# A change to a kernel

A Trainium2 kernel in raw Bass. Each change is traced through the code before it is run; then its result is given, and at the end why.

## The inputs

From the reference program:

~~~python
D_MODEL = 2048
BATCH = 1
SEQ = 256
DEPTH = 2
GRID_W = 64
CTX_LEN = 256
HEAD_DIM = 128
BLOCK = 128
ROPE_THETA = 10000.0
EPS = 1e-6
NEG_INF = -1e30
A_HEADS = 8
A_KV_HEADS = 2
A_GROUP = A_HEADS // A_KV_HEADS
WINDOW = 128
A_WIDTH = A_HEADS * HEAD_DIM
A_KV = A_KV_HEADS * HEAD_DIM
B_WIDTH = 1024
HYENA_ORDER = 2
HYENA_BANDS = 16
HYENA_EMB = 1 + 2 * HYENA_BANDS
HYENA_HID = 64
SHORT_CONV = 3
DECAY_TARGET = 1e-2
DECAY_MAX = abs(math.log(DECAY_TARGET)) / 0.3
DECAY_MIN = abs(math.log(DECAY_TARGET)) / 1.5
C_HEADS = 8
C_KV_HEADS = 2
C_GROUP = C_HEADS // C_KV_HEADS
C_WIDTH = C_HEADS * HEAD_DIM
C_KV = C_KV_HEADS * HEAD_DIM
M_HEADS = 8
Q_LORA = 512
KV_LORA = 256
NOPE_DIM = 128
ROPE_DIM = 64
V_DIM = 128
QK_DIM = NOPE_DIM + ROPE_DIM
M_WIDTH = M_HEADS * V_DIM
BRANCH = A_WIDTH + B_WIDTH
EVEN_SPLIT = (A_WIDTH, A_KV, A_KV, 3 * B_WIDTH, BRANCH)
ODD_SPLIT = (C_WIDTH, C_KV, C_KV, Q_LORA, KV_LORA, ROPE_DIM, BRANCH)
EVEN_IN = sum(EVEN_SPLIT)
~~~

The reference program's inputs, by name, type and shape:

~~~text
x: float32 [1, 256, 2048]
c: float32 [1, 2048]
ctx: float32 [1, 256, 2048]
c_ctx: float32 [2048]
ada_w: float32 [2, 2048, 6144]
ada_b: float32 [2, 6144]
norm_g: float32 [2, 2048]
w_out: float32 [2, 2048, 2048]
ev_w_in: float32 [1, 2048, 6656]
ev_qn_g: float32 [1, 128]
ev_kn_g: float32 [1, 128]
ev_sink: float32 [1, 8]
ev_conv_w: float32 [1, 3, 3072]
ev_conv_b: float32 [1, 3072]
hy_w1: float32 [1, 33, 64]
hy_b1: float32 [1, 64]
hy_f1: float32 [1, 64]
hy_w2: float32 [1, 64, 64]
hy_b2: float32 [1, 64]
hy_f2: float32 [1, 64]
hy_w3: float32 [1, 64, 4096]
hy_bias: float32 [1, 2, 1024]
od_w_in: float32 [1, 2048, 4416]
od_qn_g: float32 [1, 128]
od_kn_g: float32 [1, 128]
od_cq_g: float32 [1, 512]
od_ckv_g: float32 [1, 256]
od_wuq: float32 [1, 512, 1536]
od_wukv: float32 [1, 256, 2048]
od_mq_g: float32 [1, 192]
od_mk_g: float32 [1, 192]
~~~

## The kernel

This version passes the check below. Parts that the changes do not touch are left out, as marked.

~~~python
from contextlib import ExitStack
import numpy as np
import concourse.bass as bass
from concourse import mybir
ACT = mybir.ActivationFunctionType
ALU = mybir.AluOpType
AX = mybir.AxisListType
F32 = mybir.dt.float32
F32R = mybir.dt.float32r
P = 128
D = 2048
SEQ = 256
CTX = 256
T = SEQ + CTX
KT = D // P
# ... lines 16 to 55 left out
            "od_kr": np.ascontiguousarray(odd[:, 2304:2368].reshape(KT, P, 64).transpose(1, 0, 2)).reshape(P, KT * 64)}
def token_columns(a):
    h = np.concatenate([a["x"][0], a["ctx"][0]], axis=0)
    return {"hT": np.ascontiguousarray(h.T.reshape(KT, P, T).transpose(1, 0, 2))}
def modulation_tiles(a):
    first = a["ada_w"][0][:, :2 * D].reshape(4, 4, P, 2, 4, 512)
    first = first.transpose(4, 3, 0, 2, 1, 5)[:, ::-1]
    rest = np.stack([a["ada_w"][layer][:, 1024 * n:1024 * (n + 1)].reshape(KT, P, 1024) for layer, n in ADA_CHUNKS])
    return {"ada_first": np.ascontiguousarray(first).reshape(ADA_PIECES, P, 2048), "ada_rest": rest}
IN_TILES = ("ev_w_in", "od_w_in", "w_out", "ada_w", "x", "ctx")
IN_ROWS = ("ada_b", "norm_g", "ev_conv_w", "ev_conv_b", "ev_qn_g", "ev_kn_g", "od_qn_g", "od_kn_g", "od_cq_g",
           "od_ckv_g", "od_mq_g", "od_mk_g", "c", "c_ctx", "hy_b1", "hy_f1", "hy_b2", "hy_f2", "hy_w1", "hy_w2", "pos")
def shape_constants():
    f32 = np.float32
    c = {}
    eye = np.eye(P, dtype=f32)
    batch = np.zeros((P, 240), f32)
    batch[:, 112:128] = 1.0
    pick = np.zeros((P, 8, P), f32)
    for j in range(8):
        pick[16 * j, j, :] = 1.0
    swap128 = np.zeros((P, P), f32)
    swap64 = np.zeros((P, P), f32)
    blocks64 = np.zeros((P, P), f32)
    for m in range(P):
        swap128[(m + 64) % P, m] = 1.0
        swap64[(m // 64) * 64 + (m % 64 + 32) % 64, m] = 1.0
        blocks64[(m // 64) * 64:(m // 64) * 64 + 64, m] = 1.0
    def rope(n_rot):
        rows = SEQ // GRID_W
        row = np.repeat(np.arange(rows), GRID_W).astype(f32)
        col = np.tile(np.arange(GRID_W), rows).astype(f32)
        n_freq = n_rot // 4
        inv = (f32(THETA) ** (-np.arange(n_freq, dtype=f32) / f32(n_freq))).astype(f32)
        ang = np.concatenate([row[:, None] * inv, col[:, None] * inv], axis=-1).astype(f32)
        cos, sin = np.cos(ang).T.astype(f32), np.sin(ang).T.astype(f32)
        cc, ss = np.concatenate([cos, cos]), np.concatenate([-sin, sin])
        reps = P // n_rot
        return np.tile(cc, (reps, 1)), np.tile(ss, (reps, 1))
    ch, sh = rope(HD)
    cr, sr = rope(64)
    q = np.arange(SEQ)
    bad = np.abs(q[:, None] - q[None, :]) > 128
    mask = np.where(bad, f32(NEG_INF), f32(0)).astype(f32).reshape(2, P, SEQ).transpose(1, 0, 2).reshape(P, 2 * SEQ)
    c["core"] = np.concatenate(
        [eye, np.ones((P, P), f32), batch, np.zeros((P, 16), f32), pick.reshape(P, -1), swap128, swap64, blocks64,
         ch, sh, cr, sr, mask], axis=1).astype(f32)
    L = SEQ
    t = np.arange(L)[:, None].astype(np.float64)
    theta = np.pi * (2 * np.arange(L)[None, :] + 1) / (2 * L)
    tau = np.arange(P)[:, None].astype(np.float64) - (L - 1) / 2
    def pairs(cos, sin):
        return np.stack([cos.reshape(-1, 2, P), sin.reshape(-1, 2, P)], axis=2).reshape(-1, 4, P)
    lag = pairs(np.cos(t * theta), np.sin(t * theta)).reshape(2, P, 4 * P).transpose(1, 0, 2)
    centred = pairs(np.cos(tau * theta), np.sin(tau * theta))
    c["lag"] = np.ascontiguousarray(lag.reshape(P, 2 * 4 * P)).astype(f32)
    c["fwd"] = np.ascontiguousarray(centred.reshape(P, 4 * P)).astype(f32)
    c["inv"] = np.ascontiguousarray(centred.transpose(2, 1, 0).reshape(P, 4 * P) / L).astype(f32)
    pos = np.arange(L, dtype=f32)
    tn = pos / f32(L - 1)
    bands = np.linspace(1e-4, BANDS - 1, BANDS, dtype=f32)
    ang = (f32(2.0 * np.pi / L) * pos[:, None] * bands[None, :]).astype(f32)
    z = np.concatenate([tn[:, None], np.cos(ang), -np.sin(ang)], axis=-1).astype(f32)
    c["pos"] = np.ascontiguousarray(z.T)
    lo, hi = abs(np.log(1e-2)) / 1.5, abs(np.log(1e-2)) / 0.3
    deltas = np.linspace(hi, lo, BW, dtype=f32)
# ... lines 122 to 128 stand in the diff
    b = Plan()
    base = 16512
    at = {}
    for region, size in (("U", 65536), ("HL", 32768), ("RAW", 16384), ("EX", 8192), ("ADA", 24576), ("S", 47104), ("C", 13824),
                         ("V", 4352)):
        at[region] = base
        base += size
    assert base <= 229368
    def put(name, region, offset, shape, dt=F32):
        t = nc.alloc_sbuf_tensor_at(name, shape, dt, offset=at[region] + offset)
        return t
    K = 1024
    b.xh = put("xh", "U", 0, [P, 2, KT, 256], F32R)
    b.xl = put("xl", "U", 32 * K, [P, 2, KT, 256], F32R)
    b.wh = put("wh", "HL", 0, [P, 2, D], F32R)
    b.wl = put("wl", "HL", 16 * K, [P, 2, D], F32R)
    b.raw = put("raw", "RAW", 0, [P, 2, D])
    b.ada_acc = put("ada_acc", "ADA", 0, [P, 2, 2, 1024])
    b.ada_w = put("ada_w", "ADA", 16 * K, [P, 2, 1024])
    b.core = put("core", "C", 0, [P, 3456])
    b.cols = put("cols", "V", 0, [P, 280])
    b.ada = put("ada", "V", 1120, [P, 2, 2, 48])
    b.gain = put("gain", "V", 1888, [P, 2, KT])
    b.cond = put("cond", "V", 2016, [P, KT, 2])
    b.sink = put("sink", "V", 2144, [P, HEADS])
    b.nsink = put("nsink", "V", 2176, [P, HEADS])
    b.small = put("small", "V", 2208, [P, 4])
    b.mx = put("mx", "V", 2240, [P, 2])
    b.nb = put("nb", "V", 2272, [P, 2])
    b.rowsum = put("rowsum", "V", 2304, [P, 2])
    b.es = put("es", "V", 2336, [P, 2])
    b.den = put("den", "V", 2368, [P, 2])
    b.rden = put("rden", "V", 2400, [P, 2])
    b.condt = put("condt", "V", 2432, [P, 32])
    b.ada_part = put("ada_part", "V", 3584, [P, 2, 32])
    b.quads = put("quads", "V", 3840, [P, 32])
    b.rows = put("rows", "U", 0, [P, 3, P])
    b.mlpw = put("mlpw", "U", 2 * K, [64, 384])
    b.zpos, b.w1, b.w2 = b.mlpw[0:33, 0:256], b.mlpw[0:33, 256:320], b.mlpw[:, 320:384]
    b.mlp0 = put("mlp0", "U", 4 * K, [64, 256])
    b.mlp1 = put("mlp1", "U", 5 * K, [64, 256])
    b.mlp3 = put("mlp3", "U", 6 * K, [64, 256])
    b.w3 = [put(f"w3_{o}", "U", (8 + 16 * o) * K, [P, BW]) for o in range(2)]
    b.xsq = [put(f"xsq{h}", "U", (16 + 32 * h) * K, [P, 4, T]) for h in range(2)]
    b.decay = put("decay", "U", 40 * K, [P, 2, BW])
    b.flt = put("flt", "U", 56 * K, [P, 4, 512])
    b.kstage = put("kstage", "HL", 0, [P, 2, 4, 512])
    b.flt_s = put("flt_s", "HL", 16 * K, [P, 2, 512])
    b.flt_d = put("flt_d", "HL", 20 * K, [P, 2, 512])
    b.flt_abs = put("flt_abs", "HL", 24 * K, [P, 4, 512])
    b.hybias = put("hybias", "C", 10 * K, [1, 512])
    b.lag = put("lag", "EX", 4 * K, [P, 2, 512])
    ring = [put(f"ada_ring{i}", "ADA", 8 * i * K, [P, 2048]) for i in range(3)] + [put("ada_ring3", "C", 2 * K, [P, 2048])]
    b.ada_ring = [r[:].rearrange("p (h k n) -> p h k n", h=2, k=2) for r in ring]
    b.ada_ring.append(put("ada_ring4", "U", 12 * K, [P, 2, 4096])[:, :, 0:1024].rearrange("p h (k n) -> p h k n", k=2))
    b.condw = put("condw", "S", 32 * K, [P, KT, 32])
    b.mlp2 = put("mlp2", "S", 34 * K, [P, 256])
    b.sabs = put("sabs", "S", 36 * K, [P, 512])
    b.arow = put("arow", "S", 38 * K, [P, 2, 512])
    b.sqrow = put("sqrow", "S", 42 * K, [P, 512])
    b.tap = put("tap", "S", 44 * K, [1, 512])
    b.inv_sum = put("inv_sum", "V", 3968, [P, 2, 8])
    b.hT = put("hT", "S", 0, [P, KT, T])
    b.nsq = put("nsq", "EX", 4 * K, [P, T])
    b.nsum = put("nsum", "EX", 6 * K, [P, T])
    b.nrs = put("nrs", "V", 4032, [P, 8])
    b.nri = put("nri", "V", 4064, [P, 4])
    b.ntmp = put("ntmp", "S", 36 * K, [P, 4, T])
    b.nu = put("nu", "EX", 0, [P, 2, T])
    b.cz = put("cz", "S", 0, [P, 2, T])
    b.cx1 = put("cx1", "S", 4 * K, [P, 2, T])
    b.cx2 = put("cx2", "S", 8 * K, [P, 2, T])
    b.ztok = put("ztok", "S", 12 * K, [P, 4, 256])
    b.spec = put("spec", "S", 16 * K, [P, 4, 2, 256])
    b.prod = put("prod", "S", 24 * K, [P, 2, 512])
    b.kf = put("kf", "S", 28 * K, [P, 2, 4, 256])
    b.fwd = put("fwd", "S", 36 * K, [P, 4, P])
    b.inv = put("inv", "S", 38 * K, [P, 4, P])
    b.fold = put("fold", "S", 40 * K, [P, 2, 2, 2, P])
    b.odd = put("odd", "S", 44 * K, [P, 2, 2, P])
    b.sq = put("sq", "S", 0, [P, 2, T])
    b.qk = [put(f"qk{kv}", "S", (4 + 10 * kv) * K, [P, 5, T]) for kv in range(KV)]
    b.rq = put("rq", "V", 2560, [P, GROUP, 4])
    b.qscale = put("qscale", "V", 2624, [P, KV, GROUP * 4])
    b.nqscale = put("nqscale", "V", 2752, [P, KV, GROUP * 4])
    b.vtok = put("vtok", "S", 24 * K, [P, 2, 4, HD])
    b.sgate = put("sgate", "S", 28 * K, [P, 4, T])
    b.prob = put("prob", "S", 36 * K, [P, 2, T])
    b.probT = put("probT", "S", 40 * K, [P, 4, 256])
    b.ost = put("ost", "S", 44 * K, [P, 2, 256])
    b.th = put("th", "EX", 0, [P, 2, T])
    b.hout = put("hout", "EX", 0, [P, 2, T])
    b.rs = put("rs", "EX", 4 * K, [P, T])
    b.vpre = put("vpre", "EX", 6 * K, [P, T])
# ... lines 223 to 229 stand in the diff
    b.ckv = put("ckv", "S", 0, [P, 2, T])
    b.kgqa = put("kgqa", "S", 4 * K, [P, KV, T])
    b.krpre = put("krpre", "S", 8 * K, [P, T])
    b.vpre1 = put("vpre1", "S", 10 * K, [P, KV, T])
    b.vmla = put("vmla", "S", 16 * K, [P, 4, 1024])
    b.qr = put("qr", "S", 32 * K, [P, 4, 256])
    b.kr = put("kr", "S", 36 * K, [P, T])
    b.qrx = put("qrx", "S", 38 * K, [P, 4, P])
    b.prob1 = put("prob1", "S", 40 * K, [P, 2, T])
    b.rs1 = put("rs1", "S", 44 * K, [P, T])
    b.silu = put("silu", "S", 44 * K, [P, 2, 256])
    b.silu0 = put("silu0", "U", 60 * K, [P, 2, 256])
    b.qo = put("qo", "ADA", 0, [P, 16, 256])
    b.ckvh = put("ckvh", "ADA", 16 * K, [P, 2, T], F32R)
    b.ckvl = put("ckvl", "ADA", 20 * K, [P, 2, T], F32R)
    b.probT1 = put("probT1", "EX", 0, [P, 4, 256])
    b.sq1 = put("sq1", "EX", 4 * K, [P, 2, T])
    b.rope1 = put("rope1", "V", 2560, [P, 256])
    b.vgqa = put("vgqa", "U", 16 * K, [P, KV, 4, HD])
    b.cq = put("cq", "U", 20 * K, [P, 4, 256])
    b.cqh = put("cqh", "U", 24 * K, [P, 4, 256], F32R)
    b.cql = put("cql", "U", 28 * K, [P, 4, 256], F32R)
    at_col = 0
    views = {}
    for name, width in (("ident", P), ("ones", P), ("batch", 256), ("pick", 8 * P), ("swap128", P), ("swap64", P),
                    ("blocks64", P), ("ch", 256), ("sh", 256), ("cr", 256), ("sr", 256), ("mask", 512)):
        views[name] = b.core[:, at_col:at_col + width]
        at_col += width
    b.ident, b.ones, b.batch = views["ident"], views["ones"], views["batch"]
    b.pick = views["pick"].rearrange("p (j m) -> p j m", j=8)
    b.swap128, b.swap64, b.blocks64 = views["swap128"], views["swap64"], views["blocks64"]
    b.ch, b.sh, b.cr, b.sr = views["ch"], views["sh"], views["cr"], views["sr"]
    b.mask = views["mask"].rearrange("p (q k) -> p q k", q=2)
    return b
COL = {"ada_b": 0, "norm_g": 96, "conv_w": 128, "conv_b": 200, "ev_qn": 224, "ev_kn": 225, "od_qn": 226,
       "od_kn": 227, "cq": 228, "ckv": 232, "mq_n": 234, "mk_n": 235, "mq_r": 236, "mk_r": 237, "c": 238,
       "c_ctx": 254, "b1": 270, "f1": 271, "b2": 272, "f2": 273, "ev_qn_sw": 274, "ev_kn_sw": 275, "od_qn_sw": 276,
       "od_kn_sw": 277}
ADA_PIECES = 32
ADA_RING = 5
ADA_GROUPS = 8
ADA_GROUP_STORES = 12
ADA_CHUNKS = [(0, 4), (0, 5)] + [(1, n) for n in range(6)]
def ada_both(chunk):
    layer, n = ADA_CHUNKS[chunk]
    return layer == 0 or n < 4
def ada_piece(nc, dve, b, s, p):
    chunk, k = p // KT, p % KT
    acc = b.ada_acc[:, chunk % 2]
    w = b.ada_w[:, p % 2, :]
    dve.wait_ge(s.ada_landed[p % 2], 16 * (p // 2 + 1))
    both = ada_both(chunk)
    if k == 0:
        if chunk >= 2:
            dve.wait_ge(s.ada_folded, ada_folds(chunk - 2))
        ins = nc.vector.tensor_scalar(acc[:, 0, :], w, b.cond[:, k, 0:1], None, ALU.mult)
    else:
        dve.wait_ge(s.ada_lat, p if both else sum(16 for c in range(chunk) if ada_both(c)))
        if not both:
            dve.wait_ge(s.ada_used, p)
        ins = nc.vector.scalar_tensor_tensor(out=acc[:, 0, :], in0=w, scalar=b.cond[:, k, 0:1], in1=acc[:, 0, :],
                                             op0=ALU.mult, op1=ALU.add)
    if not both:
        ins.then_inc(s.ada_used, 1)
        if k == KT - 1:
            ada_fold(nc, dve, b, s, chunk)
# ... lines 296 to 348 left out
def filter_stage(tick):
    for f, first in enumerate(FILTER_TICK):
# ... lines 351 to 363 left out
def start_block(nc, blk, b, s, ps, g):
# ... lines 365 to 407 left out
    def _(pe):
# ... lines 409 to 434 left out
        def filters(f, stage):
            o, c = f // 2, f % 2
            if stage == 0:
# ... lines 438 to 441 left out
                for n, i in enumerate((0, 2, 1, 3)):
# ... lines 443 to 505 left out
        for n, (i, k) in enumerate(PAIR_REST):
# ... lines 507 to 583 left out
    def _(dve):
# ... lines 585 to 650 left out
        def modulation(grp):
            j, shifts = divmod(grp, 2)
            dve.wait_ge(s.ada_summed, grp + 1)
            at = 4 * j if shifts else KT + 4 * j
            turned = ps[6].rearrange("p (i q w) -> p w i q", i=4, q=4)[:, 0:2]
            chain(v.tensor_reduce(b.ada[:, 0, :, at:at + 4], turned, AX.X, ALU.add))
            v.tensor_tensor(b.ada[:, 0, :, at:at + 4], b.ada[:, 0, :, at:at + 4],
                            b.cols[:, at:at + 4].unsqueeze(1).to_broadcast([P, 2, 4]), ALU.add).then_inc(s.ada_stored, 1)
            if not shifts:
                dve.wait_ge(s.ada_stored, 3 * j + 1)
                gains = b.cols[:, COL["norm_g"] + 4 * j:COL["norm_g"] + 4 * j + 4]
                v.scalar_tensor_tensor(out=b.gain[:, :, 4 * j:4 * j + 4], in0=b.ada[:, 0, :, at:at + 4], scalar=1.0,
                                       in1=gains.unsqueeze(1).to_broadcast([P, 2, 4]), op0=ALU.add,
                                       op1=ALU.mult).then_inc(s.ada_stored, 1)
        def split(j):
            for k in range(4 * j, 4 * j + 4):
# ... lines 667 to 671 left out
                v.tensor_copy(b.xh[:, :, k, :], u).then_inc(s.norm_high, 1)
                dve.wait_ge(s.norm_high, k + 1)
                v.tensor_tensor(b.xl[:, :, k, :], u, b.xh[:, :, k, :].bitcast(F32), ALU.subtract).then_inc(s.norm_low, 1)
# ... lines 675 to 707 left out
def norm_block(nc, blk, b, s, ps, g, t):
# ... lines 709 to 715 left out
    def _(pool):
        for k in range(KT):
            pool.wait_ge(s.norm_shifted, 2 * KT + 2 * (k + 1))
            nc.gpsimd.tensor_copy(b.xh[:, :, k, :], b.nu[:, k % 2, :].rearrange("p (v t) -> p v t", v=2)).then_inc(
# ... lines 720 to 765 left out
    def _(dve):
# ... lines 767 to 775 left out
        for k in range(KT + 2):
# ... lines 777 to 780 left out
            if k >= 2:
                j = k - 2
                dve.wait_ge(s.norm_high, KT + j + 1)
                v.tensor_tensor(b.xl[:, :, j, :], b.nu[:, j % 2, :].rearrange("p (v t) -> p v t", v=2),
                                b.xh[:, :, j, :].bitcast(F32), ALU.subtract).then_inc(s.norm_low, 1)
# ... lines 786 to 812 left out
def pair_product(nc, pe, b, s, t, i, k, bank, high, low):
# ... lines 814 to 817 left out
    nc.tensor.matmul(out, wh[:, k, :], b.xh[:, :, k, :], start=(k == 0), stop=False)
    nc.tensor.matmul(out, wl[:, k, :], b.xh[:, :, k, :], start=False, stop=False)
    pe.wait_ge(s.norm_low, low)
    return nc.tensor.matmul(out, wh[:, k, :], b.xl[:, :, k, :], start=False, stop=(k == KT - 1))
def product(nc, pe, b, s, t, bank, first=0, count=2, ready=None):
# ... lines 823 to 827 left out
    if ready is not None:
        pe.wait_ge(s.lo_done, t + 1)
        for k in range(KT):
            pe.wait_ge(ready[0], k + 1)
            nc.tensor.matmul(out, wh[:, k, :], b.xh[:, seg, k, :], start=(k == 0), stop=False)
            nc.tensor.matmul(out, wl[:, k, :], b.xh[:, seg, k, :], start=False, stop=False)
            pe.wait_ge(ready[1], k + 1)
            last = nc.tensor.matmul(out, wh[:, k, :], b.xl[:, seg, k, :], start=False, stop=(k == KT - 1))
        last.then_inc(s.proj_done, 1)
        return
    for k in range(KT):
        nc.tensor.matmul(out, wh[:, k, :], b.xh[:, seg, k, :], start=(k == 0), stop=False)
        nc.tensor.matmul(out, wh[:, k, :], b.xl[:, seg, k, :], start=False, stop=False)
    pe.wait_ge(s.lo_done, t + 1)
    for k in range(KT):
        last = nc.tensor.matmul(out, wl[:, k, :], b.xh[:, seg, k, :], start=False, stop=(k == KT - 1))
# ... lines 844 to 850 left out
def ada_pieces(i):
    return (ADA_L0 + 2 * i, ADA_L0 + 2 * i + 1) if i < L0_TILES - 1 else ()
def l0_tile(i):
    if i < A0:
        g, r = divmod(i, 6)
        return "conv", (3584, 1536, 2560)[r // 2] + 256 * g + P * (r % 2)
    if i < GB:
        kv, r = divmod(i - A0, 10)
        if r == 0:
            return "norm", 1024 + P * kv
        if r == 1:
            return "v", 1280 + P * kv
        if r < 6:
            return "norm", P * (4 * kv + r - 2)
        return "gate", 4608 + P * (4 * kv + r - 6)
    return "gate", 4608 + 1024 + P * (i - GB)
def l0_weights(g, i):
    col = l0_tile(i)[1]
    return g.ev_tiles[col // P].rearrange("p (k n) -> p k n", k=KT)
def out_weights(g, layer, i):
    return g.out_tiles[layer, i].rearrange("p (k n) -> p k n", k=KT)
def l0_drains(i):
    kinds = [l0_tile(j)[0] for j in range(i + 1)]
    by_act = sum(k in ("norm", "v") for k in kinds)
    return by_act, len(kinds) - by_act
def layer0_block(nc, blk, b, s, banks, ps, g):
    t0 = 0
    view2 = lambda ap: ap.rearrange("p (v t) -> p v t", t=256)
    view2v = lambda ap: ap.rearrange("p (v t) -> p v t", t=P)
    @blk.sync
    def _(sp):
        sp.wait_ge(s.ada_summed, ADA_GROUPS)
        sp.wait_ge(s.norm_shifted, 2 * KT)
        sp.dma_start(b.fwd[:], g.fwd.rearrange("p (a c) -> p a c", a=4)).then_inc(s.core_in, 16)
        sp.dma_start(b.inv[:], g.inv.rearrange("p (a c) -> p a c", a=4)).then_inc(s.core_in, 16)
        sp.dma_start(b.core[:, 4 * P:3456], g.core[:, 4 * P:3456]).then_inc(s.core_in, 16)
        for i in range(L0_TILES):
            if i >= 4:
                load_raw(sp, b, s, i, l0_weights(g, i), (KT, P))
            if i == 0 or (i < A0 and i > 2 and i % 6 == 2):
                grp = i // 6
                if grp > 0:
                    sp.wait_ge(s.spec_mul, 16 * grp)
                for o in range(2):
                    sp.dma_start(b.kf[:, o], g.kf_d[o, grp // 2, :, :, 256 * (grp % 2):256 * (grp % 2) + 256]).then_inc(
                        s.kf_in, 16)
            if i - 4 >= 3 and (i - 4) % 6 == 3 and (i - 4) // 6 <= GROUPS:
                grp = (i - 4) // 6 - 1
                if 0 <= grp < GROUPS:
                    for c in range(2):
                        sp.wait_ge(s.mixed, 4 * grp + 3 + c)
                        sp.dma_start(g.oraw_d[2 * grp + c], b.hout[:, c, :]).then_inc(s.oraw_out, 16)
            u = attention_unit(i - 4)
            if u is not None:
                store_unit(sp, b, s, g, u)
            if i >= GB + 2:
                store_gated(sp, b, s, g, i - 2 - GB)
            if i in (GB - 2, GB - 1):
                load_mixed(sp, b, s, g, i - GB + 2)
            if GB + 2 <= i < GB + 8:
                load_mixed(sp, b, s, g, i - GB)
        load_raw(sp, b, s, L0_TILES, out_weights(g, 0, 0), (KT, P))
        for i in range(L0_TILES, L0_TILES + 4):
            u = attention_unit(i - 4)
            if u is not None:
                store_unit(sp, b, s, g, u)
# ... lines 917 to 923 stand in the diff
        pool.wait_ge(s.ada_pe_used, ADA_PIECES)
        for i in range(L0_TILES):
            for p in ada_pieces(i):
                ada_load(pool, b, s, g.ada_rest, p)
            z = hyena_job(i, 1, 4)
            if z is not None:
                grp = z // 2
                if z % 2 == 0:
                    pool.wait_ge(s.drained_dve, l0_drains(6 * grp + 1)[1])
                else:
                    pool.wait_ge(s.mixed, 4 * grp + 2)
                if z > 0:
                    pool.wait_ge(s.zT, z)
                whole = b.cz[:].rearrange("p c (v t) -> p (c v) t", v=2)
                for r in range(2):
                    nc.gpsimd.tensor_tensor(b.fold[:, :, :, r, :].rearrange("p c v t -> p (c v) t"),
                                            whole[:, :, 0:P], whole[:, :, 255:P - 1:-1],
                                            (ALU.add, ALU.subtract)[r]).then_inc(s.folded, 1)
            f = hyena_job(i, 3, 0)
            if f is not None:
                for j in range(4):
                    pool.wait_ge(s.spec_mul, 8 * f + 2 * (j + 1))
                    nc.gpsimd.tensor_tensor(
                        b.spec[:, j], b.spec[:, j], b.prod[:, j % 2, :].rearrange("p (v c) -> p v c", v=2),
                        ALU.subtract if j % 2 == 0 else ALU.add).then_inc(s.spec_add, 1)
    @blk.tensor
    def _(pe):
        def transposes(z):
            pe.wait_ge(s.folded, 2 * (z + 1))
            if z >= 1:
                pe.wait_ge(s.spec_mul, 8 * z)
            for c in range(2):
                for t in range(4):
                    last = nc.tensor.transpose(ps[4 + c][:, t * P:(t + 1) * P], b.fold[:, c, t // 2, t % 2, :], b.ident)
            last.then_inc(s.zT, 1)
        def forward(f):
            pe.wait_ge(s.ztok_ready, 2 * (f + 1))
            if f == 0:
                pe.wait_ge(s.core_in, 80)
            else:
                pe.wait_ge(s.mixed, 2 * f)
            z = b.ztok[:].rearrange("p (v h) c -> p v h c", h=2)
            for q in range(4):
                nc.tensor.matmul(view2(ps[2 + q]), b.fwd[:, q, :], z[:, :, q % 2, :], start=True, stop=True).then_inc(
                    s.spectrum, 1)
        def inverse(f):
            pe.wait_ge(s.spec_add, 4 * (f + 1))
            for c in range(2):
                if f > 0:
                    pe.wait_ge(s.mixed, 2 * f)
                for odd in range(2):
                    for v in range(2):
                        for pair in range(2):
                            q = 2 * pair + odd
                            last = nc.tensor.matmul(ps[(6, 2)[c]][:, 256 * odd + P * v:256 * odd + P * v + P],
                                                    b.spec[:, q, v, c * P:(c + 1) * P], b.inv[:, q, :],
                                                    start=(pair == 0), stop=(pair == 1))
                last.then_inc(s.inverted, 1)
        def sum_squares(kv, j):
            n = 5 * kv + j
            pe.wait_ge(s.drained_act, l0_drains(A0 + 10 * kv + (j + 1 if j else 0))[0])
            if j == 0:
                pe.wait_ge(s.ada_stored, ADA_GROUP_STORES + 3 + kv)
                if kv:
                    pe.wait_ge(s.rs_step, 2)
                nc.tensor.matmul(ps[7], b.ones, b.sq[:, n % 2, :], start=True, stop=True).then_inc(s.ssq_mm, 1)
# ... lines 990 to 1009 left out
        def scores(u):
# ... lines 1011 to 1018 left out
            for q in range(2):
                at = 256 * part + P * q
                lhs = b.qk[kv][:, 1 + head, at:at + P]
# ... lines 1022 to 1094 left out
    def _(act):
# ... lines 1096 to 1155 left out
        def exps(u):
# ... lines 1157 to 1163 left out
            for q in range(2):
                at = 4 * (n // 2) + 2 * (n % 2) + q
                a.activation(b.prob[:, q, 0:keys], ps[2 + q][:, 0:keys], ACT.Exp, bias=b.nb[:, q:q + 1],
                             scale=b.qscale[:, kv, at:at + 1], accum_out=b.rowsum[:, q:q + 1]).then_inc(s.exped, 1)
# ... lines 1168 to 1207 left out
    def _(dve):
# ... lines 1209 to 1241 left out
        def spectra(f):
# ... lines 1243 to 1249 left out
            for pair, (kc, ks) in enumerate(((0, 1), (2, 3))):
# ... lines 1251 to 1317 left out
        def softmax(u):
# ... lines 1319 to 1326 left out
            for q in range(2):
                at = 4 * (n // 2) + 2 * (n % 2) + q
                v.tensor_scalar(b.nb[:, q:q + 1], b.mx[:, q:q + 1], b.nqscale[:, kv, at:at + 1],
# ... lines 1330 to 1342 left out
            if i > 0:
                split_low(nc, dve, b, s, t0 + i + 1)
            if i in ADA_SLOTS:
                ada_store(nc, dve, b, s, ps[7], ADA_SLOTS.index(i))
            drain(i)
            if hyena_job(i, 3, 0) is not None:
                spectra(hyena_job(i, 3, 0))
            if hyena_job(i, 4, 1) is not None:
                mix(hyena_job(i, 4, 1))
            kv, r = divmod(i - A0, 10)
            if 0 <= kv < KV and r in (0, 2, 3, 4, 5):
                rope(kv, r - 1 if r else 0)
            if 0 <= kv < KV and r == 3:
                scale_key(kv)
            if 0 <= kv < KV and r == 7:
                query_scales(kv)
            if attention_unit(i - 2) is not None:
                output(attention_unit(i - 2))
            if attention_unit(i) is not None:
                softmax(attention_unit(i))
            if i >= GB:
                m = i - GB
                dve.wait_ge(s.drained_dve, l0_drains(i)[1])
                dve.wait_ge(s.back_in[m % 2], 16 * (m // 2 + 1))
                v.scalar_tensor_tensor(out=b.ofin[:, m % 2, :], in0=b.ofin[:, m % 2, :], scalar=0.5,
                                       in1=b.oback[:, m % 2, :], op0=ALU.mult, op1=ALU.mult).then_inc(
                                           s.gated_ready, 1)
            for p in ada_pieces(i) if i > 1 else (*ada_pieces(0), *ada_pieces(1)) if i else ():
                ada_piece(nc, dve, b, s, p)
def hyena_job(i, first, second):
    grp, r = divmod(i, 6)
    if r == first and grp < GROUPS:
        return 2 * grp
    if second > first and r == second and grp < GROUPS:
        return 2 * grp + 1
    if second < first and r == second and 1 <= grp <= GROUPS:
        return 2 * grp - 1
    return None
def attention_unit(i):
    kv, r = divmod(i - A0 - 8, 10)
    if 0 <= kv < KV and r < 8:
        return 8 * kv + r
    return None
def gate_index(i):
    return i - GB + 8 if i >= GB else 4 * ((i - A0) // 10) + (i - A0) % 10 - 6
def gate_slot(n):
    return GB + n - 8 if n >= 8 else A0 + 10 * (n // 4) + 6 + n % 4
def store_unit(sp, b, s, g, u):
    kv, n = divmod(u, 8)
    part = n % 2
    sp.wait_ge(s.o_ready, u + 1)
    sp.dma_start(g.o_d[4 * kv + n // 2][:, 256 * part:256 * part + 256], b.ost[:, u % 2, :]).then_inc(
        s.o_out[u % 2], 16)
def load_mixed(sp, b, s, g, m):
    if m == 0:
        sp.wait_ge(s.oraw_out, 16 * 8)
        sp.wait_ge(s.scored, 8)
    if m >= 2:
        sp.wait_ge(s.gated_ready, m - 1)
    sp.dma_start(b.oback[:, m % 2, :], g.oraw_d[m]).then_inc(s.back_in[m % 2], 16)
def store_gated(sp, b, s, g, m):
    sp.wait_ge(s.gated_ready, m + 1)
    sp.dma_start(g.o_d[8 + m], b.ofin[:, m % 2, :]).then_inc(s.gated_out[m % 2], 16)
def load_o(sp, b, s, g, k):
    if k < HEADS:
        for part in range(2):
# ... lines 1409 to 1415 stand in the diff
def out_pieces(i):
    return range(ADA_OUT + 2 * max(i - 1, 0), min(ADA_OUT + 2 * i, KT * len(ADA_CHUNKS)))
def out_block(nc, blk, b, s, banks, ps, g, layer, t0):
    segs = 2 - layer
    width = 256 * segs
    done = lambda count: 2 * KT * layer + count
    @blk.sync
    def _(sp):
        def h_load(j):
            if j >= 2:
                sp.wait_ge(s.out_added, done(segs * (j - 1)))
            sp.dma_start(b.hres[:, j % 2, 0:width], (g.hT, g.hres_d)[layer][:, j, 0:width]).then_inc(
                s.out_res_in[j % 2], 16)
        def out_store(grp):
            sp.wait_ge(s.out_copied, 2 * (grp + 1))
# ... lines 1431 to 1438 stand in the diff
                load_o(sp, b, s, g, k)
        for i in range(OUT_TILES):
            if i >= 2:
                load_raw(sp, b, s, t0 + i, out_weights(g, layer, i), (KT, P))
            if i >= 1:
                h_load(i - 1)
            if layer == 1 and i >= 7 and i % 4 == 3:
                out_store(i // 4 - 1)
        if layer == 0:
            for i in range(2):
                load_raw(sp, b, s, t0 + OUT_TILES + i, l1_weights(g, i)[0], (KT, P))
        h_load(OUT_TILES - 1)
        if layer == 1:
            out_store(3)
            for r in range(2):
                sp.wait_ge(s.out_tok_out[r], 32)
    if layer == 0:
        @blk.gpsimd
        def _(pool):
            for i in range(OUT_TILES):
                for p in out_pieces(i):
                    ada_load(pool, b, s, g.ada_rest, p)
                if i > 0:
                    sum_squares(nc, pool, b, s, i - 1, s.out_added, 2 * i)
    @blk.tensor
    def _(pe):
        def to_tokens(j):
            grp = j // 4
            pe.wait_ge(s.out_added, done(j + 1))
            if j % 4 == 0 and grp >= 2:
                pe.wait_ge(s.out_copied, 2 * (grp - 1))
            for r in range(2):
                last = nc.tensor.transpose(ps[2 + 2 * (grp % 2) + r][:, P * (j % 4):P * (j % 4) + P],
                                           b.hT[:, j, P * r:P * r + P], b.ident)
            last.then_inc(s.out_turned, 1)
        for i in range(OUT_TILES):
            if layer == 0 and i in (7, 15):
                ada_columns(nc, pe, b, s, ps[7], 6 + i // 8)
            if i >= 2:
                pe.wait_ge(s.out_added, done(segs * (i - 1)))
            elif layer:
                pe.wait_ge(s.odd_drained, len(FILLS))
            product(nc, pe, b, s, t0 + i, ps[i % 2], first=layer, count=segs,
                    ready=((s.out_o_high, s.odd_o_high)[layer], (s.out_o_low, s.odd_o_low)[layer]) if i == 0 else None)
            if layer == 1 and i >= 1:
                to_tokens(i - 1)
        if layer == 1:
            to_tokens(OUT_TILES - 1)
    @blk.scalar
    def _(act):
        def copy_out(grp):
            act.wait_ge(s.out_turned, 4 * (grp + 1))
            if grp >= 2:
                act.wait_ge(s.out_tok_out[grp % 2], 16)
            for r in range(2):
                nc.scalar.activation(b.otok[:, grp % 2, r, :], ps[2 + 2 * (grp % 2) + r], ACT.Copy).then_inc(
                    s.out_copied, 1)
# ... lines 1496 to 1502 stand in the diff
                split_high(nc, act, b, s, t0 + i + 1)
            if layer == 1 and i >= 4 and i % 4 == 0:
                copy_out(i // 4 - 1)
        if layer == 1:
            copy_out(3)
    @blk.vector
    def _(dve):
# ... lines 1510 to 1516 stand in the diff
                split_low(nc, dve, b, s, t0 + i + 1)
            if layer == 0 and i in (7, 15):
                ada_store(nc, dve, b, s, ps[7], 6 + i // 8)
            dve.wait_ge(s.proj_done, t0 + i + 1)
            dve.wait_ge(s.out_res_in[i % 2], 16 * (i // 2 + 1 + KT // 2 * layer))
            for v in range(segs):
                cols = slice(256 * v, 256 * v + 256)
                nc.vector.scalar_tensor_tensor(out=b.hT[:, i, cols], in0=ps[i % 2][:, cols],
                                               scalar=b.ada[:, layer, v, 32 + i:33 + i], in1=b.hres[:, i % 2, cols],
                                               op0=ALU.mult, op1=ALU.add).then_inc(s.out_added, 1)
            if layer == 0:
                for p in out_pieces(i):
                    ada_piece(nc, dve, b, s, p)
L1_TILES = 41
T1 = OUT0 + OUT_TILES
MLA0 = 19
NORMED = ("ckv", "kr", "k", "q", "cq", "kn", "qn", "qr")
PICK_LAG = 6
ROTATED = ("kr", "k", "q", "qr")
GROUPED = {"ckv": 2, "cq": 4, "kn": 4}
MEAN = {"ckv": 256, "cq": 512, "kr": 64, "qr": 64}
def l1_slot(i):
    if i < 2:
        return [("ckv", i, T)]
    if i == 2:
        return [("kr", 0, T)]
    if i < 5:
        return [("k", i - 3, T)]
    if i < 7:
        return [("v", i - 5, T)]
    if i < 15:
        return [("q", i - 7, 256)]
    if i < 19:
        return [("cq", i - 15, 256)]
    if i < MLA0 + 12 and (i - MLA0) % 2 == 0:
        half, r = divmod((i - MLA0) // 2, 3)
        if r == 0:
            return [("kn", 4 * half + n, T) for n in range(4)] + [("vm", 4 * half + n, T) for n in range(4)]
        pair = 2 * half + r - 1
        return [("qn", 2 * pair, 256), ("qn", 2 * pair + 1, 256), ("qr", pair, 256)]
    return [("gate", l1_gate(i), 256)]
def l1_gate(i):
    if i >= MLA0 + 12:
        return i - MLA0 - 6 if i < L1_TILES else None
    return (i - MLA0) // 2 if i > MLA0 and (i - MLA0) % 2 else None
FILLS = [f for i in range(L1_TILES) for f in l1_slot(i)]
FIRST_FILL = [sum(len(l1_slot(j)) for j in range(i)) for i in range(L1_TILES + 1)]
def fill_is(m, kinds):
    return 0 <= m < len(FILLS) and FILLS[m][0] in kinds
def count_fills(m, kinds):
    return sum(f[0] in kinds for f in FILLS[:max(m + 1, 0)])
def closes_norm(m):
    if not fill_is(m, NORMED):
        return False
    return (FILLS[m][1] + 1) % GROUPED.get(FILLS[m][0], 1) == 0
def count_norms(m):
    return sum(closes_norm(j) for j in range(m + 1))
def swap_step(m):
    return m + (1 if FILLS[m][0] == "qr" else 2)
def group_end(m):
    return fill_is(m, ("kn",)) and FILLS[m][1] % 4 == 3
def hurried(m):
    return FILLS[m][:2] == ("q", HEADS - 1)
def rotated_at(step):
    return [m for m in range(len(FILLS)) if fill_is(m, ROTATED) and swap_step(m) == step]
def swaps_before(step):
# ... lines 1583 to 1617 left out
def layer1_block(nc, blk, b, s, banks, ps, g, t0):
# ... lines 1619 to 1632 left out
    def _(pe):
        def fill(i, m):
# ... lines 1635 to 1642 left out
            if kind in ("kn", "vm"):
# ... lines 1644 to 1646 left out
                for c, (wp, xp) in enumerate(((0, b.ckvh), (0, b.ckvl), (1, b.ckvh))):
# ... lines 1648 to 1655 left out
            elif kind in ("qn", "qr"):
# ... lines 1657 to 1659 left out
                for c, (wp, xp) in enumerate(((0, b.cqh), (0, b.cql), (1, b.cqh))):
# ... lines 1661 to 1774 left out
    def _(act):
# ... lines 1776 to 1839 left out
        def gated_high(n):
            act.wait_ge(s.odd_silu, n + 1)
            a.activation(b.xh[:, 1, n, :], b.qo[:, n, :], ACT.Copy).then_inc(s.odd_o_high, 1)
# ... lines 1843 to 1886 left out
    def _(dve):
# ... lines 1888 to 1944 left out
        def gated_low(n):
            dve.wait_ge(s.odd_o_high, n + 1)
            v.tensor_tensor(b.xl[:, 1, n, :], b.qo[:, n, :], b.xh[:, 1, n, :].bitcast(F32), ALU.subtract).then_inc(
# ... lines 1948 to 1981 left out
def semaphores(nc, ctx):
    s = Plan()
    def sem(name):
        return ctx.enter_context(nc.semaphore(name))
# ... lines 1986 to 2014 left out
    s.flt_mm = sem("flt_mm")
    s.flt_sd = sem("flt_sd")
    s.flt_sum = sem("flt_sum")
    s.flt_used = sem("flt_used")
    s.gated_out = [sem(f"gated_out{i}") for i in range(2)]
    s.gated_ready = sem("gated_ready")
    s.row_kept = sem("row_kept")
    s.h_out = sem("h_out")
    s.hi_done = sem("hi_done")
    s.inverted = sem("inverted")
    s.joined = sem("joined")
    s.k_mm = sem("k_mm")
    s.k_out = sem("k_out")
    s.k_scaled = sem("k_scaled")
    s.kept = sem("kept")
    s.kf_in = sem("kf_in")
    s.lo_done = sem("lo_done")
    s.mixed = sem("mixed")
    s.mlp_arg = sem("mlp_arg")
    s.mlp_mm = sem("mlp_mm")
    s.mx_ready = sem("mx_ready")
    s.nb_ready = sem("nb_ready")
    s.norm_high = sem("norm_high")
    s.norm_low = sem("norm_low")
    s.norm_root = sem("norm_root")
    s.norm_rstd = sem("norm_rstd")
    s.norm_scaled = sem("norm_scaled")
    s.norm_spread = sem("norm_spread")
    s.norm_shifted = sem("norm_shifted")
    s.norm_summed = sem("norm_summed")
    s.normed = sem("normed")
    s.o_out = [sem(f"o_out{i}") for i in range(2)]
    s.o_ready = sem("o_ready")
    s.odd_cos = sem("odd_cos")
    s.odd_drained = sem("odd_drained")
    s.odd_exped = sem("odd_exped")
    s.odd_filled = sem("odd_filled")
    s.odd_kept = sem("odd_kept")
    s.odd_kept_half = sem("odd_kept_half")
    s.odd_kr = sem("odd_kr")
    s.odd_mx = sem("odd_mx")
    s.odd_nb = sem("odd_nb")
    s.odd_normed = sem("odd_normed")
    s.odd_o_high = sem("odd_o_high")
    s.odd_o_low = sem("odd_o_low")
    s.odd_out = sem("odd_out")
    s.odd_pick = sem("odd_pick")
    s.odd_prob = sem("odd_prob")
    s.odd_probT = sem("odd_probT")
    s.odd_pv = sem("odd_pv")
    s.odd_rden = sem("odd_rden")
    s.odd_root = sem("odd_root")
    s.odd_roped = sem("odd_roped")
    s.odd_rstd = sem("odd_rstd")
    s.odd_scored = sem("odd_scored")
    s.odd_silu = sem("odd_silu")
    s.odd_sums = sem("odd_sums")
    s.odd_swap = sem("odd_swap")
    s.odd_swap_used = sem("odd_swap_used")
    s.odd_tanhed = sem("odd_tanhed")
    s.odd_turned = sem("odd_turned")
    s.odd_twice = sem("odd_twice")
    s.odd_vT = sem("odd_vT")
    s.odd_vtok = sem("odd_vtok")
    s.odd_crossed = sem("odd_crossed")
    s.oraw_out = sem("oraw_out")
# ... lines 2081 to 2087 stand in the diff
    s.out_turned = sem("out_turned")
    s.pair_in = [sem(f"pair_in{i}") for i in range(2)]
    s.probT_mm = sem("probT_mm")
    s.probT_ready = sem("probT_ready")
    s.prob_ready = sem("prob_ready")
    s.proj_done = sem("proj_done")
    s.pv_mm = sem("pv_mm")
    s.raw_landed = [sem(f"raw_landed{i}") for i in range(2)]
    s.rden_ready = sem("rden_ready")
    s.rope_cos = sem("rope_cos")
    s.rope_sin = sem("rope_sin")
    s.roped = sem("roped")
    s.rotated_in = [sem(f"rotated_in{i}") for i in range(4)]
    s.rows_in = sem("rows_in")
    s.rs_ready = sem("rs_ready")
    s.rs_step = sem("rs_step")
    s.scored = sem("scored")
    s.spec_add = sem("spec_add")
    s.spec_mul = sem("spec_mul")
    s.spectrum = sem("spectrum")
    s.squared = sem("squared")
    s.squares_summed = sem("squares_summed")
    s.ssq_mm = sem("ssq_mm")
    s.tanhed = sem("tanhed")
    s.vT = sem("vT")
    s.vtok_ready = sem("vtok_ready")
    s.x_squared = sem("x_squared")
    s.x_summed = sem("x_summed")
    s.x_in = sem("x_in")
    s.zT = sem("zT")
    s.ztok_ready = sem("ztok_ready")
    return s
def dram_tensors(nc, aps, out):
    g = Plan()
    g.ada_first = aps["ada_first"]
    g.ada_rest = aps["ada_rest"]
    g.core = aps["core"]
    g.decay = aps["decay"]
    g.ev_sink = aps["ev_sink"]
    g.ev_tiles = aps["ev_tiles"]
    g.fwd = aps["fwd"]
    g.hy_bias = aps["hy_bias"]
    g.hy_w3 = aps["hy_w3"]
    g.inv = aps["inv"]
    g.lag = aps["lag"]
    g.mlpw = aps["mlpw"]
    g.od_kr = aps["od_kr"]
    g.od_tiles = aps["od_tiles"]
    g.out_tiles = aps["out_tiles"]
    g.od_wukv = aps["od_wukv"]
    g.od_wuq = aps["od_wuq"]
    g.rows = aps["rows"]
    g.hT = aps["hT"]
    g.out = out
    g.kf_d = nc.dram_tensor("spectra", (2, 2, P, 4, 512), F32, kind="Internal").ap()
    g.hres_d = nc.dram_tensor("residual", (P, KT, T), F32, kind="Internal").ap()
    g.oraw_d = nc.dram_tensor("mixed", (8, P, T), F32, kind="Internal").ap()
    g.o_d = nc.dram_tensor("gated", (KT, P, T), F32, kind="Internal").ap()
    return g
def hybrid_backbone(nc, g):
    b = sbuf_map(nc)
    with ExitStack() as ctx:
        banks = ctx.enter_context(nc.psum_tensor("banks", [P, 8, 512], F32))
        ps = [banks[:, i, :] for i in range(8)]
        s = semaphores(nc, ctx)
        blk = ctx.enter_context(nc.Block())
# ... lines 2154 to 2185 left out
~~~

## The check

Each version is built for the chip and then run in the instruction-level simulator with its race detector on. The run must end, and the outputs must be finite and agree with the reference within bounds. A version can fail by a data race, a semaphore race, a deadlock, NaN or inf, wrong values, a read of memory that it has not written, or a refusal by the build. The simulator fills memory that was never written with NaN and refuses most reads of bytes that still belong to an earlier tile. The race detector takes semaphore waits and drains, with what follows from them, as order. Queue order serves between TensorE's matmuls and transposes, except in the row-tile case below; on another engine it does not order a compute instruction's write after an earlier compute instruction's read, whatever the distance. It also counts as data races, when nothing orders them, two engines on one PSUM bank and 32-partition quadrant, reads included; two matmuls from different row tiles of one tiling mode into one bank and quadrant; and two Pool instructions in which different Q7 cores both read or both write the same 16 partitions, the cores being counted from each operand's start partition. A wait on an engine's compute instruction covers its earlier compute instructions. Most reads of SBUF or PSUM bytes last written under another tensor's name are refused, padding included.

## Change 1, to the kernel above

~~~diff
--- before.py
+++ after.py
@@ -122,7 +122,7 @@
     dec = np.exp(-tn[:, None] * deltas[None, :]).astype(f32)
     c["decay"] = np.ascontiguousarray(dec.reshape(2, P, BW).transpose(1, 0, 2).reshape(P, 2 * BW))
     return c
-ORING = 6
+ORING = 7
 class Plan:
     pass
 def sbuf_map(nc):
@@ -223,7 +223,7 @@
     b.qsw = put("qsw", "EX", 6 * K, [P, 2, 256])
     b.oback = put("oback", "S", 4 * K, [P, 2, T])
     b.ofin = put("ofin", "S", 8 * K, [P, 2, T])
-    b.orow = put("orow", "S", 28 * K, [P, ORING, T])
+    b.orow = [put(f"orow{n}", "S", at * K, [P, T]) for n, at in enumerate((28, 30, 32, 12, 0, 2, 34))]
     b.otok = put("otok", "S", 32 * K, [P, 2, 2, 512])
     b.hres = put("hres", "EX", 0, [P, 2, T])
     b.kn = put("kn", "S", 0, [P, HEADS, T])
@@ -917,7 +917,7 @@
             if i < L0_TILES + 2:
                 store_gated(sp, b, s, g, i - 2 - GB)
             if i == L0_TILES:
-                for k in range(3):
+                for k in range(6):
                     load_o(sp, b, s, g, k)
     @blk.gpsimd
     def _(pool):
@@ -1409,7 +1409,7 @@
             sp.wait_ge(s.o_out[part], 16 * (k + 1))
     else:
         sp.wait_ge(s.gated_out[k % 2], 16 * ((k - HEADS) // 2 + 1))
-    sp.dma_start(b.orow[:, k % ORING, :], g.o_d[k]).then_inc(s.out_o_in[k % ORING], 16)
+    sp.dma_start(b.orow[k % ORING][:], g.o_d[k]).then_inc(s.out_o_in[k % ORING], 16)
 OUT_TILES = KT
 ADA_OUT = ADA_L0 + 2 * (L0_TILES - 1)
 OUT0 = L0_TILES
@@ -1431,8 +1431,8 @@
             sp.dma_start(g.out[0, :, 512 * grp:512 * grp + 512].rearrange("(r p) n -> p r n", p=P),
                          b.otok[:, grp % 2]).then_inc(s.out_tok_out[grp % 2], 16)
         if layer == 0:
-            for k in range(3, KT):
-                if k == ORING:
+            for k in range(6, KT):
+                if k == 10:
                     load_raw(sp, b, s, t0 + 1, out_weights(g, 0, 1), (KT, P))
                 if k >= ORING:
                     sp.wait_ge(s.out_o_low, k - ORING + 1)
@@ -1496,7 +1496,7 @@
         if layer == 0:
             for k in range(KT):
                 act.wait_ge(s.out_o_in[k % ORING], 16 * (k // ORING + 1))
-                nc.scalar.activation(b.xh[:, :, k, :], b.orow[:, k % ORING, :].rearrange("p (v t) -> p v t", v=2),
+                nc.scalar.activation(b.xh[:, :, k, :], b.orow[k % ORING][:].rearrange("p (v t) -> p v t", v=2),
                                      ACT.Copy).then_inc(s.out_o_high, 1)
         for i in range(OUT_TILES):
             if i + 1 < OUT_TILES or layer == 0:
@@ -1510,7 +1510,7 @@
         if layer == 0:
             for k in range(KT):
                 dve.wait_ge(s.out_o_high, k + 1)
-                nc.vector.tensor_tensor(b.xl[:, :, k, :], b.orow[:, k % ORING, :].rearrange("p (v t) -> p v t", v=2),
+                nc.vector.tensor_tensor(b.xl[:, :, k, :], b.orow[k % ORING][:].rearrange("p (v t) -> p v t", v=2),
                                         b.xh[:, :, k, :].bitcast(F32), ALU.subtract).then_inc(s.out_o_low, 1)
         for i in range(OUT_TILES):
             if i + 1 < OUT_TILES or layer == 0:
@@ -2081,7 +2081,7 @@
     s.out_added = sem("out_added")
     s.out_copied = sem("out_copied")
     s.out_o_high = sem("out_o_high")
-    s.out_o_in = [sem(f"out_o_in{i}") for i in range(6)]
+    s.out_o_in = [sem(f"out_o_in{i}") for i in range(ORING)]
     s.out_o_low = sem("out_o_low")
     s.out_res_in = [sem(f"out_res_in{i}") for i in range(2)]
     s.out_tok_out = [sem(f"out_tok_out{i}") for i in range(2)]
~~~

### Trace

1. The diff, hunk by hunk.
 - `ORING` goes from 6 to 7.
 - `b.orow` changes from one `[P, 6, T]` tensor at S 28K to seven `[P, T]` tensors of 2 KiB each, at S 28, 30, 32, 12, 0, 2 and 34K.
 - The tail of layer 0's sync program issues `load_o` for k = 0..5 instead of 0..2.
 - The `load_o` destination becomes `b.orow[k % ORING][:]`, with the semaphore index mod 7.
 - The out block's load loop runs from k = 6, and the raw load for tile t0+1 moves from k == 6 to k == 10.
 - The ScalarE and VectorE reads of `orow` follow the new form.
 - `out_o_in` gets seven semaphores.

2. Build side. The highest byte of the new set is 36K, and S is 47104 bytes (46K), so it fits. The names `orow0`..`orow6` match no printed name. The comprehension variable `at` shadows the dict `at`, but comprehension variables are local, and `put` reads the dict from its closure. `b.orow[n][:]` is `[P, 512]` and rearranges to `[P, 2, 256]`, the shape of `xh[:, :, k, :]`. Printed semaphores number about 118, with 29 lines left out. One more fits unless those lines hold too many.

3. Old owners of the new slots during layer 0:
 - 28, 30, 32 and 34K are `sgate` slots 0..3.
 - 12K–14K is `qk[0][:, 4]` (4K + 4·2K), and earlier `ztok`. `qk[1]` starts at 14K and `ofin` ends at 12K, so neither is touched.
 - 0–4K is `sq`, and earlier `cz`.
 - `oback` (4–8K) and `ofin` (8–12K), both live at this time, are clear of every slot.

4. Slot timings. GROUPS is 4 by the counts (`oraw_out` 16 * 8), so A0 = 24, GB = 44 and L0_TILES = 52. Units 0..7 run at slots 32..39 and units 8..15 at 42..49. At sync i = 52, `attention_unit(48)` is 14, so `store_unit` waits `o_ready` >= 15. `store_gated` m = 6 then waits `gated_ready` >= 7. Only after these do the six loads start.

5. Does the load of k = 3 into 12K overtake a read of `qk[0][:, 4]`? That row is head 3 of kv 0, read by `lhs = b.qk[kv][:, 1 + head, at:at + P]` in units 6 and 7. The sync queue has seen `o_ready` 15, whose VectorE producer depends on the value product of unit 14. TensorE scored units 6 and 7 long before that, and a wait on an engine's compute instruction covers its earlier compute instructions. VectorE's rope work on this row is earlier in the same queue. `ztok` was replaced by `qk[0]` earlier still. This closes.

6. Do the loads of k = 4 and 5 into 0..4K meet a live `sq`? The last `sum_squares` is n = 9, needing the drain of tile A0+10+5 = 39. `query_scales(1)` runs at slot 41 (r == 7), and unit 8's exponential uses `b.qscale`. Unit 14 being ready therefore means that the sums have been read and ScalarE's squares written. Tiles 44..51 are gates, and the printed map gives no other layer 0 tensor at 0..4K. The later owners are `hT`, `ckv` and `kn`. Nothing rewrites the bytes between the load and the ScalarE read, so the reads find their own tensor's name.

7. Do the waits of the three extra loads hang? k = 5 waits `o_out[0]` and `o_out[1]` >= 96, which is units 10 and 11. Store u = 11 is issued at sync i = 49 and u = 14 at i = 52, so all are already queued. Could a later store's partial increments meet the wait? That depends on whether `output(u)` waits for the `ost` slot's store. Those lines are left out, but k = 0..2 have the same later stores behind them, and reusing `ost` safely needs that wait. With it, only the newest store on each semaphore is in flight, and units 10 and 11 are not the newest.

8. k = 6 goes to 34K, `sgate` slot 3, which head 7 (units 14 and 15) needs. The `load_o` wait covers only units 12 and 13. Is unit 15's read unordered? The sync queue ran `store_unit` for u = 15 at i = 53 with `sp.wait_ge(s.o_ready, u + 1)` = 16, before the out block's loop. That closes it. Slots 28, 30 and 32K serve k = 0..2 after `o_ready` 15. Their heads 4..6 ended with unit 13, so those slots are free.

9. Ring trips. k = 7 into slot 0 waits `out_o_low` >= 1, k = 9 into slot 2 waits 3, and k = 15 into slot 1 waits 9 (index 8, slot 1). VectorE's `out_o_low` follows its wait on `out_o_high`, so both readers are done. ScalarE waits 16 for k = 0..6, 32 for 7..13 and 48 for 14 and 15. Each `out_o_in` has one transfer in flight at a time, which respects the Trainium skill's rule (DMA: Bandwidth & Descriptors) that each in-flight slot needs its own semaphore.

10. DRAM side: k = 8..15 waits `gated_out`. k = 14 needs the store of m = 6 (i = 52) and k = 15 needs m = 7 (i = 53), both issued before the out block.

11. Raw load at k == 10. Before it, the sync queue has waited `out_o_low` 3. ScalarE and VectorE run their whole 16-step conversion loops before `split_high` and `split_low` of tile t0+1. They need `orow` loads there, not raw tile 53. Tile 52's raw data was issued before the tail loop. TensorE's first product uses tile 52. No cycle arises, and `load_raw` calls keep their tile order.

12. Do the `hT` writes hit live slots? Tile 0 writes S 0–2K (`orow4`), tile 1 writes 2–4K (`orow5`), tile 6 writes 12–14K (`orow3`), and tiles 14 and 15 write 28–32K. The first write follows `proj_done` t0+1. Product 0 waits `ready[0]` and `ready[1]` up to k + 1 = 16, so all `out_o_low` increments have landed. This covers VectorE's own earlier reads too, through a real semaphore chain. In time, `orow6` at 34K meets only layer 1's `kr`-area neighbours and `otok`, far later.

13. Could earlier arrival of k = 3..5 let ScalarE write `xh` while TensorE reads it for tile 51? k = 0 is loaded at the same point as before and its write precedes the others in ScalarE's queue. Whatever orders ScalarE after product 51 stands before k = 0. ScalarE's tail lines are left out, but this path does not change. The `xl` writes on VectorE follow the same argument.

14. Weighing. No fault was found. The riskiest new access is the early DMA of k = 4 and 5 over `sq` at S 0..4K, closed by `sp.wait_ge(s.o_ready, u + 1)` at u = 14 together with TensorE queue order. Next is k = 6 over `sgate` slot 3, closed by the same line at u = 15. The forecast is that the version builds, ends and agrees with the reference. What risk remains lies in the lines left out.

Verdict before the run: it passes the check (chance of passing: 90 in 100).

### Result

The version passed the check. It also gave the right result on a Trainium2 chip.

## Why change 1 passed

A near version failed with a data race:

~~~text
RaceCondition: Single-core race (core 0)
READ(sgate_127) without proper synchronization with prior op WRITE(orow3_141) that updates out_o_in3 to 16, but this READ only waited on out_o_in3 >= 0. The prior op is SDMA packets on HWDGE queue of SP (qSPDynamicHW) engines 0,1,2,3,4,5,6,7,8,9,10,11,12,13,14,15 (#142 on engine 0).
Prior Instruction I-1622 :  SP DMACopy wait:S[o_out1]>=64 out=[dt.float32@orow3_141_set:[[512, 128], [1, 512]]] in=[dt.float32@gated_set+196608:[[512, 128], [1, 512]]] queue=qSPDynamicHW mode=Copy oob_is_err=True cce_op=AluOpType.bypass single_packet=False ant_dge_precooked=True  update:S[out_o_in3]+=16
[cut]
~~~

From that version to this one:

~~~diff
--- before.py
+++ after.py
@@ -224,5 +224,5 @@
     b.oback = put("oback", "S", 4 * K, [P, 2, T])
     b.ofin = put("ofin", "S", 8 * K, [P, 2, T])
-    b.orow = [put(f"orow{n}", "S", at * K, [P, T]) for n, at in enumerate((28, 30, 32, 34, 12, 36, 38))]
+    b.orow = [put(f"orow{n}", "S", at * K, [P, T]) for n, at in enumerate((28, 30, 32, 12, 0, 2, 34))]
     b.otok = put("otok", "S", 32 * K, [P, 2, 2, 512])
     b.hres = put("hres", "EX", 0, [P, 2, T])
@@ -918,5 +918,5 @@
                 store_gated(sp, b, s, g, i - 2 - GB)
             if i == L0_TILES:
-                for k in range(5):
+                for k in range(6):
                     load_o(sp, b, s, g, k)
     @blk.gpsimd
@@ -1432,5 +1432,5 @@
                          b.otok[:, grp % 2]).then_inc(s.out_tok_out[grp % 2], 16)
         if layer == 0:
-            for k in range(5, KT):
+            for k in range(6, KT):
                 if k == 10:
                     load_raw(sp, b, s, t0 + 1, out_weights(g, 0, 1), (KT, P))
~~~

The easiest place to break is slot 3 of `sgate`, `[P, 4, T]` at S 28K, so 34K to 36K. It serves head 7, units 14 and 15.

The near version put `orow3` there. Its k = 3 load ran in the tail at i = 52, where sync had passed `o_ready` >= 15 (u = 14). The message shows that load waiting `S[o_out1]>=64`, the fourth odd-unit store, u = 7. Neither orders it against unit 15. The message reports READ(sgate_127) unordered with WRITE(orow3_141). It does not name the reading instruction; likely it is unit 15's output on VectorE, whose lines are left out.

Here 34K is `orow6`. The tail's `for k in range(6)` stops at k = 5, so k = 6 goes out in the out block, after `store_unit` at i = 53 ran `sp.wait_ge(s.o_ready, u + 1)` with u = 15, a wait for 16. k = 3 goes to 12K, the row of `qk[0]` for head 3, last needed by units 6 and 7. k = 4 and 5 go over `sq`, whose last sums feed `query_scales(1)` at slot 41.

The rule, from the check and the message: a DMA may overwrite bytes last read by a compute instruction only after a wait or an explicit drain that covers their last reader. The near version's `orow5` and `orow6` over `prob` gave no reported fault in the printed part of the message.

The trace in hindsight. Step 8 decided it: it asked whether unit 15 still reads slot 3 at 34K and closed on `o_ready` 16. That is the pair which the near run exposes with k = 3 in that slot. Steps 5, 6 and 12 close the other new slots.

Recounted: u = 14 at i = 52, u = 15 at i = 53, k = 5 waits 96 on each `o_out`, k = 15 waits `out_o_low` 9, and the printed lines hold 118 semaphores before the change and 119 after it, which agrees with step 2.

Step 7 assumed the left-out wait on `ost` reuse, and step 13 the left-out guard before the k = 0 write. Steps 5 and 8 took the unit's reads from left-out lines. The pass shows no race or hang there in the simulator; the chip run shows only a right result.

To carry over. When a DMA ring gains slots over dead tensors, list each slot's last reader and check that the wait ahead of that slot's first load, at its place in the issuing queue, covers that reader and not just the unit before it.
